# Adaptive-norm hybrid block: gMLP, convolution and windowed attention with output projection

A Trainium2 kernel in Tile, and a series of changes to it. Each change is traced through the code, then its result is given.

The kernel computes modulation vectors from `w_ada`, normalises 17 token tiles and transposes them into fp16 pairs `h_hi` and `h_lo`, and projects them with split weights on the PE array. The loop over `BT` runs `tokproj` and `proj` for each token block, while `tick` pops entries of the FIFO list `side` between matmuls: weight preparation, `make_h` for the next block and `x_norm` for the one after. `flush()` empties that list at the end of each block. Later parts project values, run the convolution and windowed attention, and form the output. Each tag has a fixed number of slots, and the traces take `tc.manual_schedule()` to mean that each engine receives its instructions in the order of the code.

## The kernel

This version passes the check below. Parts that the changes do not touch are left out, as marked.

~~~python
from contextlib import ExitStack
import numpy as np
import concourse.bass as bass
import concourse.tile as tile
import concourse.bass_isa as bass_isa
from concourse import mybir
from concourse.masks import make_identity
from concourse._compat import with_exitstack
F32 = mybir.dt.float32
F32R = mybir.dt.float32r
F16 = mybir.dt.float16
BF16 = mybir.dt.bfloat16
I32 = mybir.dt.int32
AF = mybir.ActivationFunctionType
ALU = mybir.AluOpType
AX = mybir.AxisListType
PSUM = bass.MemoryType.PSUM
DRAM = bass.MemoryType.DRAM
P = 128
D = 1024
KB = 8
LAT = 2048
CTX = 128
TOK = LAT + CTX
NT = TOK // P
HEADS = 8
ALPHA = 2.0 ** 0.25
EPS = 1e-5
TILES = [(0, 512), (512, 512), (1024, 512), (1536, 512), (2048, 128)]
XA, BA, CA, GA, U0, V0, GB = 0, 256, 512, 768, 1024, 1280, 1536
Q0, K0, VV0, GC = 1792, 2304, 2816, 3328
PJ = 3
WA_BUFS = 14
PITCH = 32
RP = 800
RAWN = 528
RSL = 767
RSP = 1008
RB_ROW0 = [0, 4, 12, 20]
RB_NROW = [11, 15, 15, 12]
COL0 = [0, 8, 24, 32]
UNITS = [(rb, j) for rb in range(4) for j in range(4)]
MASK_OFF = [0, 3 * 352, 3 * (352 + 480)]
MASK_N = 3 * (352 + 480 + 384)
def window_masks():
    import ml_dtypes
    m = np.full((P, MASK_N), -1e30, np.float32)
    for rb, rk in ((0, 0), (1, 1), (3, 2)):
# ... lines 49 to 59 left out
def hybrid_step(ctx: ExitStack, tc: tile.TileContext, x_prompt, x_sample, cache_k, cache_v, c, c_ctx,
# ... lines 61 to 63 left out
    V, S, G, PE, SP = nc.vector, nc.scalar, nc.gpsimd, nc.tensor, nc.sync
    def open_pool(name, bufs=1, **kw):
        g = tc.tile_pool(name=name, bufs=bufs, **kw)
        return g, g.__enter__()
    def close_pool(g):
        g.__exit__(None, None, None)
    ctx.enter_context(tc.manual_schedule())
    dram = ctx.enter_context(tc.tile_pool(name="scr", bufs=1, space=DRAM))
    rp_d = dram.tile([HEADS, RP], F32, name="rp_d")
    rs_d = dram.tile([HEADS, P, RSP], F32, name="rs_d")
    v_d = dram.tile([LAT, 4, 256], F16, name="v_d")
    y_d = dram.tile([8, P, TOK], F32, name="y_d")
    g_d = dram.tile([4, D], F32, name="g_d")
    cons = ctx.enter_context(tc.tile_pool(name="cons", bufs=1, side="left"))
    wr = ctx.enter_context(tc.tile_pool(name="wr", bufs=3, side="left"))
    wst = ctx.enter_context(tc.tile_pool(name="wst", bufs=1, side="left"))
    brA = ctx.enter_context(tc.tile_pool(name="brA", bufs=1, side="left"))
    tmpA = ctx.enter_context(tc.tile_pool(name="tmpA", bufs=1, side="left"))
    yst = ctx.enter_context(tc.tile_pool(name="yst", bufs=2, side="left"))
    ident = cons.tile([P, P], F32, name="ident")
    make_identity(nc, ident)
    scal = cons.tile([P, 320], F32, name="scal")
    ncol = [0]
    def col(n=1):
        i = ncol[0]
        ncol[0] += n
        assert ncol[0] <= 320
        return scal[:, i:i + n]
    def pow2(bound, floor, n=1):
        b, inv, s = col(n), col(n), col(n)
        V.tensor_scalar(out=b, in0=bound, scalar1=floor, scalar2=None, op0=ALU.max)
        V.tensor_scalar(out=b.bitcast(I32), in0=b.bitcast(I32), scalar1=0x7F800000, scalar2=None,
                        op0=ALU.bitwise_and)
        V.tensor_scalar(out=inv, in0=b, scalar1=2.0 ** -14, scalar2=None, op0=ALU.mult)
        V.reciprocal(out=s, in_=inv)
        return s, inv
    def mul(*xs, const=None):
        o = col()
        if len(xs) == 1:
            V.tensor_scalar(out=o, in0=xs[0], scalar1=const, scalar2=None, op0=ALU.mult)
        else:
            V.tensor_scalar(out=o, in0=xs[0], scalar1=xs[1], scalar2=1.0 if const is None else const,
                            op0=ALU.mult, op1=ALU.mult)
        return o
    def all_max(x, n=1):
        o = col(n)
        G.partition_all_reduce(o, x, P, bass_isa.ReduceOp.absmax)
        return o
    def rsqrt(v, y, t):
        V.tensor_scalar(out=t.bitcast(I32), in0=v.bitcast(I32), scalar1=1, scalar2=None,
                        op0=ALU.logical_shift_right)
        V.tensor_scalar(out=y.bitcast(I32), in0=t.bitcast(I32), scalar1=-1, scalar2=0x5F3759DF,
                        op0=ALU.mult, op1=ALU.add)
        for _ in range(3):
            V.tensor_tensor(out=t, in0=y, in1=y, op=ALU.mult)
            V.scalar_tensor_tensor(out=t, in0=t, scalar=-0.5, in1=v, op0=ALU.mult, op1=ALU.mult)
            V.scalar_tensor_tensor(out=y, in0=t, scalar=1.5, in1=y, op0=ALU.add, op1=ALU.mult)
    def w_dma(pool, c0, n, tag):
        st = pool.tile([P, KB, n], F32, name="wstage", tag=tag)
        SP.dma_start(out=st, in_=w_in[0, :, c0:c0 + n].rearrange("(k p) f -> p k f", p=P))
        return dict(st=st)
    def w_max(*ds):
        am = col(len(ds))
        for i, d in enumerate(ds):
            V.tensor_reduce(out=am[:, i:i + 1], in_=d["st"], op=ALU.max, apply_absolute_value=True, axis=AX.XY)
        am = all_max(am, len(ds))
        s, inv = pow2(am, 1e-30, len(ds))
        for i, d in enumerate(ds):
            d["am"], d["s"], d["inv"] = am[:, i:i + 1], s[:, i:i + 1], inv[:, i:i + 1]
    def w_split(d, w, pool_engine):
        st, s = d.pop("st"), d["s"]
        if pool_engine:
            G.tensor_scalar(out=st, in0=st, scalar1=s, scalar2=1.0, op0=ALU.mult, op1=ALU.mult)
            S.activation(out=w[:, 0], in_=st, func=AF.Copy)
            G.tensor_tensor(out=w[:, 1], in0=st, in1=w[:, 0], op=ALU.subtract)
        else:
            S.activation(out=w[:, 0], in_=st, func=AF.Copy, scale=s)
            V.scalar_tensor_tensor(out=w[:, 1], in0=st, scalar=s, in1=w[:, 0], op0=ALU.mult, op1=ALU.subtract)
        d["w"] = w
    def w_scale(d):
        d["c"] = mul(d["inv"], inv_h)
    conv_sb = cons.tile([P, 2, 3], F32, name="conv_sb")
    xg, xp = open_pool("xphase", side="right")
    mg, modp = open_pool("modp", side="left")
    pg, bps = open_pool("bps", bufs=2, space=PSUM)
    def src_rows(i):
        return x_sample[0, i * P:(i + 1) * P, :] if i < NT - 1 else x_prompt[0]
    xn_t = {}
    def x_load(i):
        xt = xp.tile([P, D], F32, name="xt", bufs=8)
        SP.dma_start(out=xt, in_=src_rows(i))
        xn_t[i] = xt
    def x_stats(i, mv):
        st = xp.tile([P, 2, 6], F32, name="bst", bufs=2)
        for q in range(2):
            V.bn_stats(out=st[:, q, :], in_=xn_t[i][:, q * 512:(q + 1) * 512])
        V.bn_aggr(out=mv[:, 0:2], in_=st)
    def ln_chain(mv):
        V.tensor_scalar(out=mv[:, :, 1], in0=mv[:, :, 1], scalar1=EPS, scalar2=None, op0=ALU.add)
        rsqrt(mv[:, :, 1], mv[:, :, 2], mv[:, :, 3])
        V.scalar_tensor_tensor(out=mv[:, :, 3], in0=mv[:, :, 0], scalar=-1.0, in1=mv[:, :, 2], op0=ALU.mult, op1=ALU.mult)
    def x_chain(mv):
        v, y, t = mv[:, :, 1], mv[:, :, 2], mv[:, :, 3]
        V.tensor_scalar(out=v, in0=v, scalar1=EPS, scalar2=None, op0=ALU.add)
        V.tensor_scalar(out=t.bitcast(I32), in0=v.bitcast(I32), scalar1=1, scalar2=None, op0=ALU.logical_shift_right)
        V.tensor_scalar(out=y.bitcast(I32), in0=t.bitcast(I32), scalar1=-1, scalar2=0x5F3759DF, op0=ALU.mult, op1=ALU.add)
        for _ in range(3):
            G.tensor_tensor(out=t, in0=y, in1=y, op=ALU.mult)
            G.tensor_tensor(out=t, in0=t, in1=v, op=ALU.mult)
            G.tensor_scalar(out=t, in0=t, scalar1=-0.5, scalar2=1.5, op0=ALU.mult, op1=ALU.add)
            G.tensor_tensor(out=y, in0=y, in1=t, op=ALU.mult)
        G.tensor_tensor(out=t, in0=mv[:, :, 0], in1=y, op=ALU.mult)
        G.tensor_scalar(out=t, in0=t, scalar1=-1.0, scalar2=0.0, op0=ALU.mult, op1=ALU.add)
    def x_norm(i, mv):
        S.activation(out=xn_t[i], in_=xn_t[i], func=AF.Identity, scale=mv[:, 2:3], bias=mv[:, 3:4])
    sc = modp.tile([P, KB, 2], F32, name="sc")
    sct = modp.tile([P, KB, 2], F32, name="sct")
    SP.dma_start(out=sc[:, :, 0], in_=c[0].rearrange("(k p) -> p k", p=P))
    SP.dma_start(out=sc[:, :, 1], in_=c_ctx.rearrange("(k p) -> p k", p=P))
    bt = modp.tile([16, P], F32, name="bt")
    SP.dma_start(out=bt, in_=b_ada[0, 0:2 * D].rearrange("(b p) -> b p", p=P))
    S.activation(out=sct, in_=sc, func=AF.Tanh, scale=0.5)
    V.tensor_scalar(out=sct, in0=sct, scalar1=0.5, scalar2=0.5, op0=ALU.mult, op1=ALU.add)
    V.tensor_tensor(out=sc, in0=sc, in1=sct, op=ALU.mult)
    sc4 = cons.tile([P, KB, 4], F32R, name="sc4")
    S.activation(out=sc4[:, :, 0:2], in_=sc, func=AF.Copy)
    V.tensor_tensor(out=sc4[:, :, 2:4], in0=sc, in1=sc4[:, :, 0:2].bitcast(F32), op=ALU.subtract)
    wB = {}
    UG = {"u0": U0, "g0": GB, "u1": U0 + P, "g1": GB + P}
    was = {}
    def ada_dma(part, k):
        was[part, k] = modp.tile([P, D], F32, name="wa", bufs=WA_BUFS)
        SP.dma_start(out=was[part, k], in_=w_ada[0, k * P:(k + 1) * P, part * D:(part + 1) * D])
    for k in range(KB):
        ada_dma(0, k)
        if k == 0:
            x_load(NT - 1)
    wB["v"] = w_dma(brA, V0, 256, "z")
    x_load(0)
    for k in range(KB):
        ada_dma(1, k)
        if k == 5:
            wB["u0"] = w_dma(wr, UG["u0"], P, "wring")
        elif k == 6:
            wB["g0"] = w_dma(wr, UG["g0"], P, "wring")
    x_load(1)
    wB["u1"] = w_dma(wr, UG["u1"], P, "wring")
    wB["g1"] = w_dma(wst, UG["g1"], P, "wstage")
    wsp = xp.tile([P, 4, P], F32, name="wsp", tag="hf", bufs=2)
    SP.dma_start(out=wsp, in_=w_sp[0].rearrange("g p q -> p g q"))
    gln = xp.tile([P, 256], F32, name="gln")
    bln = xp.tile([P, 256], F32, name="bln")
    SP.dma_start(out=gln, in_=gln_g[0:1, :].broadcast_to([P, 256]))
    SP.dma_start(out=bln, in_=gln_b[0:1, :].broadcast_to([P, 256]))
    bsb = xp.tile([P, 2, P], F32, name="bsb")
# ... lines 219 to 223 left out
    modT_ps = bps.tile([P, 3, 16], F32, name="modT_ps", tag="vps")
    PE.transpose(modT_ps[:, 2, :], bt, ident[0:16, 0:16])
    bT = modp.tile([P, 16], F32, name="bT")
    V.tensor_copy(bT, modT_ps[:, 2, :])
    V.tensor_scalar(out=bT[:, 8:16], in0=bT[:, 8:16], scalar1=1.0, scalar2=None, op0=ALU.add)
    modT = cons.tile([P, 16, 2], F32, name="modT")
    mvp = modp.tile([P, 2, 4], F32, name="mvp")
    tp16 = []
    m4s = {}
    def mod_part(part):
        m4 = m4s[part]
        mT = modT_ps[:, part, :].rearrange("p (b m) -> p b m", m=2)
        for b in range(8):
            PE.transpose(mT[:, b, :], m4[:, b // 4, (b % 4) * P:(b % 4) * P + P], ident[0:2, 0:2])
        sl = slice(8 * part, 8 * part + 8)
        V.tensor_tensor(out=modT[:, sl], in0=mT, in1=bT[:, sl].rearrange("p (b o) -> p b o", o=1).to_broadcast([P, 8, 2]), op=ALU.add)
    for part in range(2):
        ps = [bps.tile([P, 512], F32, name="m4ps", tag=t, bufs=b) for t, b in ((("pj", 3), ("pj", 3)), (("pj", 3), ("sps", 1)))[part]]
        for k in range(KB):
            for g in range(2):
                PE.matmul(out=ps[g][0:2, :], lhsT=sc[:, k, :], rhs=was[part, k][:, g * 512:(g + 1) * 512],
                          start=(k == 0), stop=(k == KB - 1))
            if (part, k) == (0, 2):
                x_stats(NT - 1, mvp[:, 0])
                ln_chain(mvp[:, 0:1])
                x_norm(NT - 1, mvp[:, 0])
            if (part, k) == (1, 1):
                mod_part(0)
                w_max(wB["v"])
                w_split(wB["v"], xp.tile([P, 2, KB, 256], F16, name="wB", bufs=4), False)
            if (part, k) == (1, 4):
                x_stats(0, mvp[:, 1])
                ln_chain(mvp[:, 1:2])
                x_norm(0, mvp[:, 1])
                for h in range(2):
                    tp = bps.tile([P, 512], F32, name="tp", tag="tp")
                    for j in range(4):
                        PE.transpose(tp[:, j * P:(j + 1) * P], xn_t[NT - 1][:, (4 * h + j) * P:(4 * h + j + 1) * P], ident)
                    tp16.append(tp)
        m4s[part] = modp.tile([2, 2, 512], F32, name="m4", bufs=2)
        S.activation(out=m4s[part][:, 0], in_=ps[0][0:2, :], func=AF.Copy)
        V.tensor_copy(m4s[part][:, 1], ps[1][0:2, :])
    mod_part(1)
    mm = col(2)
    V.tensor_reduce(out=mm[:, 0:1], in_=modT[:, 0:8, :], op=ALU.max, apply_absolute_value=True, axis=AX.XY)
    V.tensor_reduce(out=mm[:, 1:2], in_=modT[:, 8:16, :], op=ALU.max, apply_absolute_value=True, axis=AX.XY)
    mm = all_max(mm, 2)
    b1, b2 = col(), col()
    V.scalar_tensor_tensor(out=b1, in0=mm[:, 1:2], scalar=32.0, in1=mm[:, 0:1], op0=ALU.mult, op1=ALU.add)
    s_h, inv_h = pow2(b1, 1e-20)
    V.tensor_scalar(out=modT, in0=modT, scalar1=s_h, scalar2=None, op0=ALU.mult)
    close_pool(mg)
    hg, hp_ = open_pool("hp", side="left")
    h_hi = hp_.tile([P, KB, TOK], F16, name="h_hi")
    h_lo = hp_.tile([P, KB, TOK], F16, name="h_lo")
    def transposed(t0, n, k0, g):
        tp = bps.tile([P, 512], F32, name="tp", tag="tp")
        for k in range(k0, k0 + g):
            for i in range(n // P):
                o = (k - k0) * n + i * P
                PE.transpose(tp[:, o:o + P], xn_t[t0 // P + i][:, k * P:(k + 1) * P], ident)
        return tp
    def make_h(t0, n, k0, g, tp=None):
        m = 0 if t0 < LAT else 1
        if tp is None:
            tp = transposed(t0, n, k0, g)
        hf = xp.tile([P, 512], F32, name="hf", bufs=2)
        for k in range(k0, k0 + g):
            a = slice((k - k0) * n, (k - k0 + 1) * n)
            S.activation(out=hf[:, a], in_=tp[:, a], func=AF.Identity, scale=modT[:, 8 + k, m:m + 1],
                         bias=modT[:, k, m:m + 1])
        hv = hf[:, 0:g * n].rearrange("p (g n) -> p g n", g=g)
        hi = h_hi[:, k0:k0 + g, t0:t0 + n]
        V.tensor_copy(hi, hv)
        G.tensor_tensor(out=h_lo[:, k0:k0 + g, t0:t0 + n], in0=hv, in1=hi, op=ALU.subtract)
    side = []
    acc = [0.0]
    period = [1e9]
    def tick(ns):
        if not side:
            return
        acc[0] += ns
        while side and acc[0] >= period[0]:
            acc[0] -= period[0]
            side.pop(0)()
    def flush():
        while side:
            side.pop(0)()
    def proj(ps, w, mov, n):
        for k in range(KB):
            for i, (a, b) in enumerate(((0, h_hi), (0, h_lo), (1, h_hi))):
                PE.matmul(out=ps, lhsT=w[:, a, k, :], rhs=mov(b, k), start=(k == 0 and i == 0),
                          stop=(k == KB - 1 and i == 2))
                tick(n / 2.4)
    def nat(t0, n):
        return lambda b, k: b[:, k, t0:t0 + n]
    def tokproj(ps, w, i):
        for k in range(KB):
            for q, (a, b) in enumerate(((h_hi, 0), (h_hi, 1), (h_lo, 0))):
                PE.matmul(out=ps, lhsT=a[:, k, i * P:(i + 1) * P], rhs=w[:, b, k, :],
                          start=(k == 0 and q == 0), stop=(k == KB - 1 and q == 2))
                tick(256 / 2.4)
    def gate(ps, wd, n, pool, nm):
        th = pool.tile([P, 512], F32, name=nm, tag=nm)
        S.activation(out=th[:, :n], in_=ps, func=AF.Tanh, scale=wd["ch"])
        V.scalar_tensor_tensor(out=th[:, :n], in0=th[:, :n], scalar=1.0, in1=ps, op0=ALU.add, op1=ALU.mult)
        return th
    wV = []
    def dma_wv(p):
        wV.append(w_dma(brA, VV0 + 256 * p, 256, "z"))
    def split_wv(p):
        w_split(wV[p], xp.tile([P, 2, KB, 256], F16, name="wV", tag="wB", bufs=4), False)
        w_scale(wV[p])
    jobs = []
    for hp in range(4):
        jobs += [("q", hp, Q0 + P * hp), ("k", hp, K0 + P * hp), ("gc", hp, GC + P * hp)]
        cb = hp // 2
        if hp % 2 == 0:
            jobs += [("xa", cb, XA + P * cb), ("ca", cb, CA + P * cb)]
        else:
            jobs += [("ba", cb, BA + P * cb), ("ga", cb, GA + P * cb)]
    wj = {}
    def job_dma(n):
        if n < len(jobs):
            wj[n] = w_dma(wst, jobs[n][2], P, "wstage")
    def job_max(n):
        if n < len(jobs):
            w_max(wj[n])
    def job_split(n):
        if n < len(jobs):
            w_split(wj[n], wr.tile([P, 2, KB, P], F16, name="wring"), True)
            w_scale(wj[n])
    def skew_bias(h):
        SP.dma_start(out=bass.AP(tensor=rs_d.tensor, offset=rs_d.offset + h * P * RSP,
                                 ap=[[16 * RSP + 32, 8], [RSP + 1, 16], [1, RSL]]),
                     in_=bass.AP(tensor=rp_d.tensor, offset=rp_d.offset + h * RP, ap=[[0, 8], [0, 16], [1, RSL]]))
    V.tensor_tensor(out=b2, in0=mm[:, 1:2], in1=mm[:, 0:1], op=ALU.add)
    V.tensor_scalar(out=b2, in0=b2, scalar1=1024.0, scalar2=None, op0=ALU.mult)
    BT = [(LAT, 128), (0, 128), (128, 128), (256, 256), (512, 256), (768, 256), (1024, 512), (1536, 512)]
    wug = {"u": xp.tile([P, 2, KB, 256], F16, name="wB", bufs=4), "g": xp.tile([P, 2, KB, 256], F16, name="wB", bufs=4)}
    def prep_ug(cb):
        u, g = wB["u%d" % cb], wB["g%d" % cb]
        w_max(u, g)
        if cb == 0:
            for j in range(2):
                make_h(LAT, P, 4 * j, 4, tp16[j])
            w_scale(wB["v"])
        w_split(u, wug["u"][:, :, :, cb * P:cb * P + P], False)
        w_split(g, wug["g"][:, :, :, cb * P:cb * P + P], cb == 1)
        w_scale(u)
        w_scale(g)
        g["ch"] = mul(g["c"], const=0.5)
        g["cu"] = mul(g["ch"], u["c"])
    wspT = xp.tile([P, 4, P], F32, name="wspT")
    cv_sb = xp.tile([P, 512], F32, name="cv_sb")
    ckm = col(2)
    def prep_consts():
        wst_ps = bps.tile([P, 4, P], F32, name="wst_ps", tag="tp")
        for g in range(4):
            PE.transpose(wst_ps[:, g, :], wsp[:, g, :], ident)
        S.activation(out=wspT, in_=wst_ps, func=AF.Copy)
    def load_cache():
        SP.dma_start(out=conv_sb[:, 0, :], in_=conv_w[0, :, 0:P].rearrange("t p -> p t"))
        SP.dma_start(out=conv_sb[:, 1, :], in_=conv_w[0, :, P:2 * P].rearrange("t p -> p t"))
        SP.dma_start(out=cv_sb, in_=cache_v[0, 0].rearrange("t h d -> t (h d)"))
        ck_sb = tmpA.tile([P, 512], F32, name="ck_sb", tag="cvt", bufs=2)
        SP.dma_start(out=ck_sb, in_=cache_k[0, 0].rearrange("t h d -> t (h d)"))
        rp_sb = xp.tile([HEADS, RP], F32, name="rp_sb", tag="ug", bufs=2)
        G.memset(rp_sb, 0.0)
        SP.dma_start(out=rp_sb[:, 144:144 + 480].rearrange("h (r c) -> h r c", c=PITCH)[:, :, 0:31], in_=rpb[0])
        SP.dma_start(out=rp_d, in_=rp_sb)
        return ck_sb
    def cache_max(ck_sb):
        V.tensor_reduce(out=ckm[:, 0:1], in_=ck_sb, op=ALU.max, apply_absolute_value=True, axis=AX.X)
        V.tensor_reduce(out=ckm[:, 1:2], in_=cv_sb, op=ALU.max, apply_absolute_value=True, axis=AX.X)
    def spatial(t0, n, vln, ug):
        for cb in range(2):
            sps = bps.tile([P, 512], F32, name="sps", tag="sps", bufs=1)
            for i in range(n // P):
                for g in range(2):
                    PE.matmul(out=sps[64 * g:64 * g + 64, i * P:(i + 1) * P],
                              lhsT=vln[i][:, cb * P + 64 * g:cb * P + 64 * g + 64],
                              rhs=wspT[:, 2 * cb + g, :], start=True, stop=True)
            yb = yst.tile([P, 512], F32, name="yb", tag="yst")
            for i in range(n // P):
                V.tensor_tensor(out=yb[:, i * P:(i + 1) * P], in0=sps[:, i * P:(i + 1) * P], in1=bsb[:, cb, :], op=ALU.add)
            V.scalar_tensor_tensor(out=yb[:, :n], in0=yb[:, :n], scalar=wB["g%d" % cb]["cu"], in1=ug[:, cb, :n],
                                   op0=ALU.mult, op1=ALU.mult)
            SP.dma_start(out=y_d[2 + cb, :, t0:t0 + n], in_=yb[:, :n])
    prep_ug(0)
    pend = []
    for ti, (t0, n) in enumerate(BT):
        nb = n // P
        xs = [(BT[ti + 2][0] + i * P) // P for i in range(BT[ti + 2][1] // P)] if ti + 2 < len(BT) else []
        for i in {0: (7,), 1: (8,), 2: (9,), 3: (10, 11), 4: (12, 13), 5: (14, 15)}.get(ti, ()):
            x_load(i)
        if ti == 2:
            ck_sb = load_cache()
        if ti == 3:
            side.append(lambda: cache_max(ck_sb))
            dma_wv(0)
        if ti == 5:
            side.append(lambda: w_max(wV[0]))
            side.append(lambda: split_wv(0))
            side.append(lambda: dma_wv(1))
        if ti == 6:
            job_dma(0)
            side.append(lambda: w_max(wV[1]))
        if ti + 1 < len(BT):
            n0, nn = BT[ti + 1]
            gk = 512 // nn
            for k in range(0, KB, gk):
                side.append(lambda k=k, n0=n0, nn=nn, gk=gk: make_h(n0, nn, k, gk))
        if xs:
            mx = xp.tile([P, 4, 4], F32, name="mx", bufs=2)
            for j, i in enumerate(xs):
                side.append(lambda i=i, mx=mx, j=j: x_stats(i, mx[:, j]))
            side.append(lambda mx=mx, m=len(xs): x_chain(mx[:, 0:m]))
            for j, i in enumerate(xs):
                side.append(lambda i=i, mx=mx, j=j: x_norm(i, mx[:, j]))
        if ti + 1 < len(BT):
            est = 24 * nb * 107 + 96 * n / 2.4
            period[0] = max(500.0, (est - 1500.0) / len(side))
            acc[0] = 0.5 * period[0]
        mv = xp.tile([P, 4, 4], F32, name="mv", bufs=2)
        vraw = xp.tile([P, 4, 256], F32, name="vraw", bufs=2)
        for i in range(nb):
            vps = bps.tile([P, 256], F32, name="vps", tag="vps")
            tokproj(vps, wB["v"]["w"], t0 // P + i)
            S.activation(out=vraw[:, i], in_=vps, func=AF.Copy, scale=wB["v"]["c"])
            if ti == 0:
                prep_ug(1)
                prep_consts()
            st = xp.tile([P, 6], F32, name="bst2", bufs=2)
            V.bn_stats(out=st, in_=vraw[:, i])
            V.bn_aggr(out=mv[:, i, 0:2], in_=st)
        ln_chain(mv[:, 0:nb])
        vln = []
        for i in range(nb):
            vl = vraw[:, i]
            G.tensor_scalar(out=vl, in0=vl, scalar1=mv[:, i, 2:3], scalar2=mv[:, i, 3:4], op0=ALU.mult, op1=ALU.add)
            G.tensor_tensor(out=vl, in0=vl, in1=gln, op=ALU.mult)
            G.tensor_tensor(out=vl, in0=vl, in1=bln, op=ALU.add)
            vln.append(vl)
        if ti == 7:
            side.append(lambda: split_wv(1))
        ug = xp.tile([P, 2, 512], F32, name="ug", bufs=2)
        for cb in range(2):
            ups = bps.tile([P, 512], F32, name="ups", tag="pj", bufs=3)
            proj(ups[:, :n], wug["u"][:, :, :, cb * P:cb * P + P], nat(t0, n), n)
            gps = bps.tile([P, 512], F32, name="gps", tag="pj", bufs=3)
            proj(gps[:, :n], wug["g"][:, :, :, cb * P:cb * P + P], nat(t0, n), n)
            th = gate(gps[:, :n], wB["g%d" % cb], n, tmpA, "th")
            V.tensor_tensor(out=ug[:, cb, :n], in0=ups[:, :n], in1=th[:, :n], op=ALU.mult)
        if pend:
            spatial(*pend.pop())
        pend.append((t0, n, vln, ug))
        flush()
    gps4 = [bps.tile([4, 512], F32, name="gp%d" % g, tag="tp") for g in range(2)]
    gws = {}
    def gate_dma(k):
        if k < KB:
            gws[k] = xp.tile([P, D], F32, name="wa", tag="xt", bufs=8)
            SP.dma_start(out=gws[k], in_=w_ada[0, k * P:(k + 1) * P, 2 * D:3 * D])
    def gate_block(k):
        if k > 0:
            ws = gws.pop(k - 1)
            for g in range(2):
                for q in range(2):
                    PE.matmul(out=gps4[g], lhsT=sc4[:, k - 1, :], rhs=ws[q][:, g * 512:(g + 1) * 512],
                              start=(k == 1 and q == 0), stop=(k == KB and q == 1))
        if k < KB:
            wh = xp.tile([P, D], F32R, name="wah", tag="xt", bufs=8)
            wl = xp.tile([P, D], F32R, name="wal", tag="xt", bufs=8)
            S.activation(out=wh, in_=gws[k], func=AF.Copy)
            V.tensor_tensor(out=wl, in0=gws[k], in1=wh.bitcast(F32), op=ALU.subtract)
            gws[k] = wh, wl
        gate_dma(k + 2)
    def gate_end():
        gba = xp.tile([4, D], F32, name="gba", tag="xt", bufs=8)
        G.memset(gba, 0.0)
        SP.dma_start(out=gba[0:2], in_=b_ada[0:1, 2 * D:3 * D].broadcast_to([2, D]))
        for g in range(2):
            V.tensor_tensor(out=gba[:, g * 512:(g + 1) * 512], in0=gps4[g], in1=gba[:, g * 512:(g + 1) * 512], op=ALU.add)
        SP.dma_start(out=g_d, in_=gba)
    gate_dma(0)
    gate_dma(1)
    for k in range(KB + 1):
        side.append(lambda k=k: gate_block(k))
    side.append(gate_end)
    side.append(lambda: job_max(0))
    side.append(lambda: job_split(0))
    side.append(lambda: job_dma(1))
    for h in range(HEADS):
        side.append(lambda h=h: skew_bias(h))
    side.append(lambda: job_max(1))
    side.append(lambda: job_split(1))
    side.append(lambda: job_dma(2))
    acc[0] = 0.0
    period[0] = 3000.0
    cam = all_max(ckm, 2)
    v_ctx = cons.tile([P, 4, 256], F16, name="v_ctx")
    v_pr = cons.tile([P, 4, 256], F16, name="v_pr")
    inv_v = []
    def bound(am):
        b = col()
        V.tensor_scalar(out=b, in0=am, scalar1=b2, scalar2=1.02, op0=ALU.mult, op1=ALU.mult)
        return b
    def prep_v(p):
        b = bound(wV[p]["am"])
        V.tensor_tensor(out=b, in0=b, in1=cam[:, 1:2], op=ALU.max)
        s_v, iv = pow2(b, 1.0)
        inv_v.append(iv)
        wV[p]["cv"] = mul(wV[p]["c"], s_v)
        hv = v_ctx[:, 2 * p:2 * p + 2, :]
        cvs = cv_sb[:, 256 * p:256 * p + 256].rearrange("t (a b) -> t a b", a=2)
        S.activation(out=hv[:, :, 0:P], in_=cvs, func=AF.Copy, scale=s_v)
        V.scalar_tensor_tensor(out=hv[:, :, P:256], in0=cvs, scalar=s_v, in1=hv[:, :, 0:P], op0=ALU.mult, op1=ALU.subtract)
    prep_v(0)
    prep_v(1)
    for p in range(2):
        cv = wV[p]["cv"]
        for i in range(NT):
            if p == 0 and i == 1:
                spatial(*pend.pop())
            vps = bps.tile([P, 256], F32, name="vvps", tag="vps")
            tokproj(vps, wV[p]["w"], i)
            if i < NT - 1:
                vt = xp.tile([P, 2, 256], F16, name="vt", bufs=3)
# ... lines 553 to 559 left out
            else:
                nv = xp.tile([P, 256], F32, name="nv", tag="hf", bufs=2)
# ... lines 562 to 568 left out
    QS = ap.tile([P, 2, TOK], F16, name="QS")
    KH = ap.tile([P, 2, TOK + CTX], F16, name="KH")
    KL = ap.tile([P, 2, TOK + CTX], F16, name="KL")
    VW = ap.tile([P, 8, 4, 256], F16, name="VW")
    sgc = ap.tile([P, TOK], F32, name="sgc")
    TB = ap.tile([P, 4, 608], F32, name="TB")
    PH = ap.tile([P, 3, 2 * 640], F16, name="PH")
    msk = ap.tile([P, MASK_N], BF16, name="msk")
# ... lines 577 to 579 left out
    z = brA.tile([P, 2180], F32, name="z", tag="z")
    G.memset(z, 0.0)
    def zr(t0, n):
        o = 1 if t0 < LAT else 2
        return z[:, t0 + o:t0 + o + n]
    def unit_view(b, k, rb):
        return b[:, k, rb * 512:(rb + 1) * 512].rearrange("p (r j c) -> p j r c", r=8, j=4)
    def qmov(t0, n):
        if t0 < LAT:
            return lambda b, k: unit_view(b, k, t0 // 512)
        return nat(t0, n)
    def gather_v(hp):
        for j in range(4):
            for r in range(4):
                src = bass.AP(tensor=v_d.tensor, offset=v_d.offset + (r * 64 + COL0[j]) * 1024 + hp * 256,
                              ap=[[1024, 32], [4 * 64 * 1024, 8], [1, 256]])
                SP.dma_start(out=VW[r * 32:(r + 1) * 32, :, j, :], in_=src)
    raws = {}
    def load_raw(hp):
        for h in range(2):
            r = ap.tile([P, RAWN], F32, name="raw%d" % h)
            SP.dma_start(out=r, in_=rs_d[2 * hp + h, :, 239:239 + RAWN])
            raws[h] = r
    st_ = {}
    def scale_raw(sig):
        for h in range(2):
            G.tensor_scalar(out=raws[h], in0=raws[h], scalar1=sig, scalar2=1.0, op0=ALU.mult, op1=ALU.mult)
    def tslot(u):
        rb, j = UNITS[u]
        return 2 * ((rb * 3 + (0, 1, 1, 2)[j]) % 2)
    def make_tables(u):
        if u >= 16:
            return
        rb, j = UNITS[u]
        if j == 2:
            return
        n = 32 * RB_NROW[rb]
        off = 144 + (0 if rb == 0 else -128) + (0, -8, -8, -16)[j]
        mo = MASK_OFF[(0, 1, 1, 2)[rb]] + n * (0, 1, 1, 2)[j]
        for h in range(2):
            G.tensor_tensor(out=TB[:, tslot(u) + h, P:P + n], in0=raws[h][:, off:off + n],
                            in1=msk[:, mo:mo + n], op=ALU.add)
    class Attn:
        def __init__(self, hp):
            self.hp = hp
            self.k = 0
            self.p = {}
            self.pt = {}
            self.ys = None
            self.ph = 0
        def left(self):
            return self.k < 2 * 19
        def step(self):
            k, half = divmod(self.k, 2)
            self.k += 1
            if half == 0:
                if k < 17:
                    self.scores(k)
                    make_tables(k + 1)
            else:
                if k >= 2:
                    self.values(k - 2)
                if k < 17:
                    self.split(k)
        def scores(self, u):
            sp = []
            for h in range(2):
                s = aps.tile([P, 2, 512], F32, name="s", tag="s", bufs=2)
# ... lines 648 to 664 left out
            for h in range(2):
                s, n = sp[h]
                pt = ap.tile([P, 608], F32, name="pt", bufs=3)
                sm = ap.tile([P, 4], F32, name="sm", bufs=8)
# ... lines 669 to 679 left out
        def split(self, u):
# ... lines 681 to 689 left out
            for pt, sm, n in pr:
# ... lines 691 to 696 left out
                t = ap.tile([P, 10, P], F16, name="ptr", bufs=4)
# ... lines 698 to 700 left out
        def values(self, u):
            t, nch, n = self.pt.pop(u)
            hp = self.hp
            o = aps.tile([P, P], F32, name="o", tag="o")
# ... lines 705 to 715 left out
            if u < 16:
                rb, j = UNITS[u]
                if j == 0:
                    self.ys = yst.tile([P, 8, 64], F32, name="yc", tag="yst")
# ... lines 720 to 724 left out
            else:
                ys = yst.tile([P, P], F32, name="yp", tag="yst")
# ... lines 727 to 729 left out
    def open_out():
        close_pool(ag)
        post["og"], post["op"] = open_pool("outp", side="right")
        post["wo"] = post["op"].tile([P, 2, KB, D], F32R, name="wo")
        wo_dma(0)
        wo_dma(1)
    def wo_dma(k):
        if k < KB:
            post[k] = post["op"].tile([P, D], F32, name="wos", tag="wos", bufs=2)
            SP.dma_start(out=post[k], in_=w_out[0, k * P:(k + 1) * P, :])
    def wo_split(k):
        st = post.pop(k)
        wo = post["wo"]
        S.activation(out=wo[:, 0, k, :], in_=st, func=AF.Copy)
        V.tensor_tensor(out=wo[:, 1, k, :], in0=st, in1=wo[:, 0, k, :].bitcast(F32), op=ALU.subtract)
        wo_dma(k + 2)
    later = []
    cidx = 0
    while cidx < len(jobs):
# ... lines 749 to 764 left out
        if kind == "ba":
# ... lines 766 to 769 left out
            def conv(ti):
# ... lines 771 to 774 left out
                ct = tmpA.tile([P, 512], F32, name="cvt", bufs=2)
                for q in range(3):
                    o = ct if q == 0 else tmpA.tile([P, 512], F32, name="c2")
# ... lines 778 to 783 left out
        for ti, (t0, n) in enumerate(TILES):
            if kind == "ba":
                p1 = aps.tile([P, 512], F32, name="p1", tag="pj", bufs=PJ)
# ... lines 787 to 790 left out
                p2 = aps.tile([P, 512], F32, name="p2", tag="pj", bufs=PJ)
                proj(p2[:, :n], wg_["w"], nat(t0, n), n)
                th = gate(p2[:, :n], wg_, n, tmpA, "th")
                ya = yst.tile([P, 512], F32, name="ya", tag="yst")
# ... lines 795 to 804 left out
            ps = aps.tile([P, 512], F32, name="pj", tag="pj", bufs=PJ)
# ... lines 806 to 815 left out
            elif kind == "k":
# ... lines 817 to 822 left out
                if ti == 0:
                    cps = aps.tile([P, P], F32, name="cps", tag="o")
# ... lines 825 to 830 left out
                if ti == 4:
                    rng = (2048, TOK + CTX)
                    kp = tmpA.tile([P, P], F32, name="kp", tag="th")
                    S.activation(out=kp, in_=ps, func=AF.Copy, scale=wd["c"])
                    def put_k(kp=kp, idx=idx):
                        kps = aps.tile([P, P], F32, name="kps", tag="o")
                        PE.transpose(kps, kp, ident)
                        kpt = tmpA.tile([P, P], F32, name="kpt", tag="c2")
                        S.activation(out=kpt, in_=kps, func=AF.Copy)
                        SP.dma_start(out=new_k[0, 0, :, 2 * idx:2 * idx + 2, :].rearrange("t h d -> t (h d)"), in_=kpt)
# ... lines 841 to 860 left out
            if kind == "q" and ti == 3:
                ckt = tmpA.tile([P, P], F32, name="ckt", tag="c2")
# ... lines 863 to 893 left out
    gam = o2.tile([P, D], F32, name="gam")
    bet = o2.tile([P, D], F32, name="bet")
# ... lines 896 to 898 left out
    for m in range(2):
        g_ = o2.tile([P, D], F32, name="gt%d" % m)
        SP.dma_start(out=g_, in_=g_d[m:m + 1, :].broadcast_to([P, D]))
        g2 = o2.tile([P, D], F32, name="g2", tag="r", bufs=3)
# ... lines 903 to 906 left out
    def out_load(i):
        if i >= NT:
            return
        yf = op_.tile([P, 8, P], F32, name="yf", tag="wos", bufs=2)
        SP.dma_start(out=yf, in_=y_d[:, :, i * P:(i + 1) * P].rearrange("f p t -> p f t"))
        xts[i] = o2.tile([P, D], F32, name="xr", bufs=3)
        SP.dma_start(out=xts[i], in_=src_rows(i))
        yhs[i] = yf
    def out_split(i):
        if i >= NT:
            return
        yf = yhs[i]
        yh = op_.tile([P, 2, 8, P], F32R, name="yh", bufs=2)
        S.activation(out=yh[:, 0], in_=yf, func=AF.Copy)
        V.tensor_tensor(out=yh[:, 1], in0=yf, in1=yh[:, 0].bitcast(F32), op=ALU.subtract)
        yhs[i] = yh
# ... lines 923 to 925 left out
    for i in range(NT):
# ... lines 927 to 929 left out
        ps = ops.tile([P, 2, 512], F32, name="ps")
# ... lines 931 to 935 left out
        r = o2.tile([P, D], F32, name="r", bufs=3)
        st = o2.tile([P, 2, 6], F32, name="ost", bufs=2)
# ... lines 938 to 943 left out
        mv = o2.tile([P, 6], F32, name="omv", bufs=2)
# ... lines 945 to 956 left out
_INS = ['x_prompt', 'x_sample', 'cache_k', 'cache_v', 'c', 'c_ctx', 'w_ada', 'b_ada', 'w_in', 'conv_w',
        'gmlp_ln_g', 'gmlp_ln_b', 'w_spatial', 'b_spatial', 'rpb', 'w_out', 'ln_g', 'ln_b']
_OUTS = [((1, 128, 1024), 'float32'), ((1, 2048, 1024), 'float32'),
         ((1, 1, 128, 8, 64), 'float32'), ((1, 1, 128, 8, 64), 'float32')]
def kernel(**inputs):
# ... lines 962 to 970 left out
    for name, a in vals.items():
        arrays[f"in_{name}_dram"] = a
        args.append(nc.dram_tensor(f"in_{name}_dram", a.shape, _mybir.dt.from_np(a.dtype), kind="ExternalInput").ap())
    for i, (shape, dtype) in enumerate(_OUTS):
        dt = _mybir.dt.from_np(_np.dtype(dtype))
        args.append(nc.dram_tensor(f"out_{i}_dram", shape, dt, kind="ExternalOutput").ap())
# ... lines 977 to 981 left out
~~~

## The check

Each version is built for the chip and then run in the instruction-level simulator with its race detector on. The run must end, and the outputs must be finite and agree with the reference within bounds. A version can fail by a data race (a PSUM bank conflict among them), a semaphore race, a deadlock, NaN or inf, wrong values, a read of memory that it has not written, or a refusal by the build. The simulator fills memory that was never written with NaN and refuses most reads of bytes that still belong to an earlier tile. Tile gives a tile its slot at its first write; tiles of one tag take their slots in the order in which the code first writes them, while other ready work may be reordered; a deadlock over slots is found when the kernel is built.

## Change 1, to the kernel above

~~~diff
--- before.py
+++ after.py
@@ -202,10 +202,8 @@
     x_load(0)
     for k in range(KB):
         ada_dma(1, k)
-        if k == 5:
-            wB["u0"] = w_dma(wr, UG["u0"], P, "wring")
-        elif k == 6:
-            wB["g0"] = w_dma(wr, UG["g0"], P, "wring")
+    for nm in ("u0", "g0"):
+        wB[nm] = w_dma(wr, UG[nm], P, "wring")
     x_load(1)
     wB["u1"] = w_dma(wr, UG["u1"], P, "wring")
     wB["g1"] = w_dma(wst, UG["g1"], P, "wstage")
@@ -229,14 +227,6 @@
     modT = cons.tile([P, 16, 2], F32, name="modT")
     mvp = modp.tile([P, 2, 4], F32, name="mvp")
     tp16 = []
-    m4s = {}
-    def mod_part(part):
-        m4 = m4s[part]
-        mT = modT_ps[:, part, :].rearrange("p (b m) -> p b m", m=2)
-        for b in range(8):
-            PE.transpose(mT[:, b, :], m4[:, b // 4, (b % 4) * P:(b % 4) * P + P], ident[0:2, 0:2])
-        sl = slice(8 * part, 8 * part + 8)
-        V.tensor_tensor(out=modT[:, sl], in0=mT, in1=bT[:, sl].rearrange("p (b o) -> p b o", o=1).to_broadcast([P, 8, 2]), op=ALU.add)
     for part in range(2):
         ps = [bps.tile([P, 512], F32, name="m4ps", tag=t, bufs=b) for t, b in ((("pj", 3), ("pj", 3)), (("pj", 3), ("sps", 1)))[part]]
         for k in range(KB):
@@ -247,8 +237,7 @@
                 x_stats(NT - 1, mvp[:, 0])
                 ln_chain(mvp[:, 0:1])
                 x_norm(NT - 1, mvp[:, 0])
-            if (part, k) == (1, 1):
-                mod_part(0)
+            if (part, k) == (1, 0):
                 w_max(wB["v"])
                 w_split(wB["v"], xp.tile([P, 2, KB, 256], F16, name="wB", bufs=4), False)
             if (part, k) == (1, 4):
@@ -260,10 +249,14 @@
                     for j in range(4):
                         PE.transpose(tp[:, j * P:(j + 1) * P], xn_t[NT - 1][:, (4 * h + j) * P:(4 * h + j + 1) * P], ident)
                     tp16.append(tp)
-        m4s[part] = modp.tile([2, 2, 512], F32, name="m4", bufs=2)
-        S.activation(out=m4s[part][:, 0], in_=ps[0][0:2, :], func=AF.Copy)
-        V.tensor_copy(m4s[part][:, 1], ps[1][0:2, :])
-    mod_part(1)
+        m4 = modp.tile([2, 2, 512], F32, name="m4", bufs=2)
+        S.activation(out=m4[:, 0], in_=ps[0][0:2, :], func=AF.Copy)
+        V.tensor_copy(m4[:, 1], ps[1][0:2, :])
+        mT = modT_ps[:, part, :].rearrange("p (b m) -> p b m", m=2)
+        for b in range(8):
+            PE.transpose(mT[:, b, :], m4[:, b // 4, (b % 4) * P:(b % 4) * P + P], ident[0:2, 0:2])
+        sl = slice(8 * part, 8 * part + 8)
+        V.tensor_tensor(out=modT[:, sl], in0=mT, in1=bT[:, sl].rearrange("p (b o) -> p b o", o=1).to_broadcast([P, 8, 2]), op=ALU.add)
     mm = col(2)
     V.tensor_reduce(out=mm[:, 0:1], in_=modT[:, 0:8, :], op=ALU.max, apply_absolute_value=True, axis=AX.XY)
     V.tensor_reduce(out=mm[:, 1:2], in_=modT[:, 8:16, :], op=ALU.max, apply_absolute_value=True, axis=AX.XY)
@@ -426,7 +419,7 @@
             side.append(lambda: w_max(wV[0]))
             side.append(lambda: split_wv(0))
             side.append(lambda: dma_wv(1))
-        if ti == 6:
+        if ti == 5:
             job_dma(0)
             side.append(lambda: w_max(wV[1]))
         if ti + 1 < len(BT):
@@ -434,30 +427,29 @@
             gk = 512 // nn
             for k in range(0, KB, gk):
                 side.append(lambda k=k, n0=n0, nn=nn, gk=gk: make_h(n0, nn, k, gk))
-        if xs:
-            mx = xp.tile([P, 4, 4], F32, name="mx", bufs=2)
-            for j, i in enumerate(xs):
-                side.append(lambda i=i, mx=mx, j=j: x_stats(i, mx[:, j]))
-            side.append(lambda mx=mx, m=len(xs): x_chain(mx[:, 0:m]))
-            for j, i in enumerate(xs):
-                side.append(lambda i=i, mx=mx, j=j: x_norm(i, mx[:, j]))
+        mv = xp.tile([P, 8, 4], F32, name="mv", bufs=2)
+        for j, i in enumerate(xs):
+            side.append(lambda i=i, mv=mv, j=nb + j: x_norm(i, mv[:, j]))
         if ti + 1 < len(BT):
             est = 24 * nb * 107 + 96 * n / 2.4
-            period[0] = max(500.0, (est - 1500.0) / len(side))
+            period[0] = max(700.0, (est - 3500.0) / len(side))
             acc[0] = 0.5 * period[0]
-        mv = xp.tile([P, 4, 4], F32, name="mv", bufs=2)
         vraw = xp.tile([P, 4, 256], F32, name="vraw", bufs=2)
-        for i in range(nb):
-            vps = bps.tile([P, 256], F32, name="vps", tag="vps")
-            tokproj(vps, wB["v"]["w"], t0 // P + i)
-            S.activation(out=vraw[:, i], in_=vps, func=AF.Copy, scale=wB["v"]["c"])
-            if ti == 0:
-                prep_ug(1)
-                prep_consts()
-            st = xp.tile([P, 6], F32, name="bst2", bufs=2)
-            V.bn_stats(out=st, in_=vraw[:, i])
-            V.bn_aggr(out=mv[:, i, 0:2], in_=st)
-        ln_chain(mv[:, 0:nb])
+        for i in range(max(nb, len(xs))):
+            if i < nb:
+                vps = bps.tile([P, 256], F32, name="vps", tag="vps")
+                tokproj(vps, wB["v"]["w"], t0 // P + i)
+                S.activation(out=vraw[:, i], in_=vps, func=AF.Copy, scale=wB["v"]["c"])
+                if ti == 0:
+                    prep_ug(1)
+                    prep_consts()
+            if i < len(xs):
+                x_stats(xs[i], mv[:, nb + i])
+            if i < nb:
+                st = xp.tile([P, 6], F32, name="bst2", bufs=2)
+                V.bn_stats(out=st, in_=vraw[:, i])
+                V.bn_aggr(out=mv[:, i, 0:2], in_=st)
+        ln_chain(mv[:, 0:nb + len(xs)])
         vln = []
         for i in range(nb):
             vl = vraw[:, i]
~~~

The change loads `u0` and `g0` after the second `ada_dma` loop, inlines `mod_part`, moves `job_dma(0)` to `ti == 5`, and folds `x_stats` and the reciprocal square root for the block after next into the main loop's `mv` and `ln_chain`. Two things are to be checked: whether every queued `x_norm` is popped only after `ln_chain` has filled its `mv` columns, and whether `w_max(wV[1])` runs after `dma_wv(1)`.

`tick` starts at half a period, so entry m of `side` leaves at (m − 0.5) periods. Each `tokproj` adds 24 × 256/2.4 = 2560, and `ln_chain(mv[:, 0:nb + len(xs)])` follows all `nb` of them. `x_norm` entries are appended last. The first one leaves in block 0 at 2.5 × 1396 = 3490 and in block 1 at 2.5 × 1047 = 2617. In block 2 it leaves at 4.5 × 700 = 3150. All three exceed 2560. Blocks 3, 4 and 5 give 9331, 6680 and 9278 against 5120, and blocks 6 and 7 queue none. `x_stats` fills columns `nb + i` inside the same loop, so every `x_norm` follows its `ln_chain`.

At `ti == 5` the list receives `w_max(wV[0])`, `split_wv(0)`, `dma_wv(1)`, then `w_max(wV[1])`. `side.pop(0)` keeps that order, and `wV[1]` is looked up only when popped, after its append. The single `z` slot is last read by `split_wv(0)`, ahead of that load. `job_dma(0)` reuses the `wstage` slot that `prep_ug(1)` consumed in block 0.

Verdict: it passes the check.

Result: the version passed the check.

## Change 2, on top of change 1

~~~diff
--- before.py
+++ after.py
@@ -162,18 +162,6 @@
         V.tensor_scalar(out=mv[:, :, 1], in0=mv[:, :, 1], scalar1=EPS, scalar2=None, op0=ALU.add)
         rsqrt(mv[:, :, 1], mv[:, :, 2], mv[:, :, 3])
         V.scalar_tensor_tensor(out=mv[:, :, 3], in0=mv[:, :, 0], scalar=-1.0, in1=mv[:, :, 2], op0=ALU.mult, op1=ALU.mult)
-    def x_chain(mv):
-        v, y, t = mv[:, :, 1], mv[:, :, 2], mv[:, :, 3]
-        V.tensor_scalar(out=v, in0=v, scalar1=EPS, scalar2=None, op0=ALU.add)
-        V.tensor_scalar(out=t.bitcast(I32), in0=v.bitcast(I32), scalar1=1, scalar2=None, op0=ALU.logical_shift_right)
-        V.tensor_scalar(out=y.bitcast(I32), in0=t.bitcast(I32), scalar1=-1, scalar2=0x5F3759DF, op0=ALU.mult, op1=ALU.add)
-        for _ in range(3):
-            G.tensor_tensor(out=t, in0=y, in1=y, op=ALU.mult)
-            G.tensor_tensor(out=t, in0=t, in1=v, op=ALU.mult)
-            G.tensor_scalar(out=t, in0=t, scalar1=-0.5, scalar2=1.5, op0=ALU.mult, op1=ALU.add)
-            G.tensor_tensor(out=y, in0=y, in1=t, op=ALU.mult)
-        G.tensor_tensor(out=t, in0=mv[:, :, 0], in1=y, op=ALU.mult)
-        G.tensor_scalar(out=t, in0=t, scalar1=-1.0, scalar2=0.0, op0=ALU.mult, op1=ALU.add)
     def x_norm(i, mv):
         S.activation(out=xn_t[i], in_=xn_t[i], func=AF.Identity, scale=mv[:, 2:3], bias=mv[:, 3:4])
     sc = modp.tile([P, KB, 2], F32, name="sc")
@@ -350,19 +338,18 @@
         SP.dma_start(out=bass.AP(tensor=rs_d.tensor, offset=rs_d.offset + h * P * RSP,
                                  ap=[[16 * RSP + 32, 8], [RSP + 1, 16], [1, RSL]]),
                      in_=bass.AP(tensor=rp_d.tensor, offset=rp_d.offset + h * RP, ap=[[0, 8], [0, 16], [1, RSL]]))
+    for j in range(2):
+        make_h(LAT, P, 4 * j, 4, tp16[j])
+    w_scale(wB["v"])
     V.tensor_tensor(out=b2, in0=mm[:, 1:2], in1=mm[:, 0:1], op=ALU.add)
     V.tensor_scalar(out=b2, in0=b2, scalar1=1024.0, scalar2=None, op0=ALU.mult)
-    BT = [(LAT, 128), (0, 128), (128, 128), (256, 256), (512, 256), (768, 256), (1024, 512), (1536, 512)]
+    BT = [(LAT, 128), (0, 128), (128, 128), (256, 256), (512, 512), (1024, 512), (1536, 512)]
     wug = {"u": xp.tile([P, 2, KB, 256], F16, name="wB", bufs=4), "g": xp.tile([P, 2, KB, 256], F16, name="wB", bufs=4)}
     def prep_ug(cb):
         u, g = wB["u%d" % cb], wB["g%d" % cb]
         w_max(u, g)
-        if cb == 0:
-            for j in range(2):
-                make_h(LAT, P, 4 * j, 4, tp16[j])
-            w_scale(wB["v"])
         w_split(u, wug["u"][:, :, :, cb * P:cb * P + P], False)
-        w_split(g, wug["g"][:, :, :, cb * P:cb * P + P], cb == 1)
+        w_split(g, wug["g"][:, :, :, cb * P:cb * P + P], False)
         w_scale(u)
         w_scale(g)
         g["ch"] = mul(g["c"], const=0.5)
@@ -389,6 +376,7 @@
     def cache_max(ck_sb):
         V.tensor_reduce(out=ckm[:, 0:1], in_=ck_sb, op=ALU.max, apply_absolute_value=True, axis=AX.X)
         V.tensor_reduce(out=ckm[:, 1:2], in_=cv_sb, op=ALU.max, apply_absolute_value=True, axis=AX.X)
+    prep_ug(0)
     def spatial(t0, n, vln, ug):
         for cb in range(2):
             sps = bps.tile([P, 512], F32, name="sps", tag="sps", bufs=1)
@@ -403,12 +391,12 @@
             V.scalar_tensor_tensor(out=yb[:, :n], in0=yb[:, :n], scalar=wB["g%d" % cb]["cu"], in1=ug[:, cb, :n],
                                    op0=ALU.mult, op1=ALU.mult)
             SP.dma_start(out=y_d[2 + cb, :, t0:t0 + n], in_=yb[:, :n])
-    prep_ug(0)
     pend = []
+    nxt = {1: mvp[:, 1:2]}
     for ti, (t0, n) in enumerate(BT):
         nb = n // P
         xs = [(BT[ti + 2][0] + i * P) // P for i in range(BT[ti + 2][1] // P)] if ti + 2 < len(BT) else []
-        for i in {0: (7,), 1: (8,), 2: (9,), 3: (10, 11), 4: (12, 13), 5: (14, 15)}.get(ti, ()):
+        for i in {1: range(7, 8), 3: range(8, 12), 4: range(12, 16)}.get(ti, ()):
             x_load(i)
         if ti == 2:
             ck_sb = load_cache()
@@ -457,7 +445,7 @@
             G.tensor_tensor(out=vl, in0=vl, in1=gln, op=ALU.mult)
             G.tensor_tensor(out=vl, in0=vl, in1=bln, op=ALU.add)
             vln.append(vl)
-        if ti == 7:
+        if ti == 6:
             side.append(lambda: split_wv(1))
         ug = xp.tile([P, 2, 512], F32, name="ug", bufs=2)
         for cb in range(2):
@@ -467,8 +455,8 @@
             proj(gps[:, :n], wug["g"][:, :, :, cb * P:cb * P + P], nat(t0, n), n)
             th = gate(gps[:, :n], wB["g%d" % cb], n, tmpA, "th")
             V.tensor_tensor(out=ug[:, cb, :n], in0=ups[:, :n], in1=th[:, :n], op=ALU.mult)
-        if pend:
-            spatial(*pend.pop())
+            if cb == 0 and pend:
+                spatial(*pend.pop())
         pend.append((t0, n, vln, ug))
         flush()
     gps4 = [bps.tile([4, 512], F32, name="gp%d" % g, tag="tp") for g in range(2)]
~~~

The change cuts `BT` to seven blocks, regroups `x_load`, moves the prompt `make_h` ahead of `prep_ug(0)`, calls `spatial` between column blocks, and deletes `x_chain`. Two things are to be checked: whether each `x_norm` in `side` still pops after the `ln_chain` that writes its `mv` columns, and whether each `x_load` takes an `xt` slot whose transposes are already issued.

Entry m of `side` leaves at (m − 0.5) periods, and each `tokproj` before `ln_chain` adds 2560. Block 0 holds two `make_h` and one `x_norm`: 2.5 × 1396 = 3490 against 2560. Block 1 gives 2.5 × 1047 = 2617 against 2560, and block 2 gives 4.5 × 700 = 3150 against 2560. In block 3 nine entries stand in front: 9.5 × 913 = 8679 against 5120. In block 4 eight do: 8.5 × 2271 = 19303 against 10240. Every `x_norm` therefore follows its `ln_chain`.

Tag `xt` has 8 slots for the 17 tiles of `x_load`, so nine of these loads reuse one: 7, 8–11 and 12–15. Before block 1, tile 16 was transposed into `tp16`. Before block 3, `flush()` has issued `make_h` for tiles 0 to 3, and before block 4 for tiles 4 to 7. That releases nine tiles in time.

`split_wv(1)` now enters at `ti == 6`, the last block, after its `tokproj` calls, so the `wB["v"]` slot can be released for it. `spatial` still reads the previous block's finished `vln` and `ug`, whose tags have 2 slots each.

Verdict: it passes the check.

Result: the version passed the check.

## Change 3, on top of change 1

~~~diff
--- before.py
+++ after.py
@@ -202,8 +202,10 @@
     x_load(0)
     for k in range(KB):
         ada_dma(1, k)
-    for nm in ("u0", "g0"):
-        wB[nm] = w_dma(wr, UG[nm], P, "wring")
+        if k == 5:
+            wB["u0"] = w_dma(wr, UG["u0"], P, "wring")
+        elif k == 6:
+            wB["g0"] = w_dma(wr, UG["g0"], P, "wring")
     x_load(1)
     wB["u1"] = w_dma(wr, UG["u1"], P, "wring")
     wB["g1"] = w_dma(wst, UG["g1"], P, "wstage")
@@ -227,6 +229,14 @@
     modT = cons.tile([P, 16, 2], F32, name="modT")
     mvp = modp.tile([P, 2, 4], F32, name="mvp")
     tp16 = []
+    m4s = {}
+    def mod_part(part):
+        m4 = m4s[part]
+        mT = modT_ps[:, part, :].rearrange("p (b m) -> p b m", m=2)
+        for b in range(8):
+            PE.transpose(mT[:, b, :], m4[:, b // 4, (b % 4) * P:(b % 4) * P + P], ident[0:2, 0:2])
+        sl = slice(8 * part, 8 * part + 8)
+        V.tensor_tensor(out=modT[:, sl], in0=mT, in1=bT[:, sl].rearrange("p (b o) -> p b o", o=1).to_broadcast([P, 8, 2]), op=ALU.add)
     for part in range(2):
         ps = [bps.tile([P, 512], F32, name="m4ps", tag=t, bufs=b) for t, b in ((("pj", 3), ("pj", 3)), (("pj", 3), ("sps", 1)))[part]]
         for k in range(KB):
@@ -237,7 +247,8 @@
                 x_stats(NT - 1, mvp[:, 0])
                 ln_chain(mvp[:, 0:1])
                 x_norm(NT - 1, mvp[:, 0])
-            if (part, k) == (1, 0):
+            if (part, k) == (1, 1):
+                mod_part(0)
                 w_max(wB["v"])
                 w_split(wB["v"], xp.tile([P, 2, KB, 256], F16, name="wB", bufs=4), False)
             if (part, k) == (1, 4):
@@ -249,14 +260,10 @@
                     for j in range(4):
                         PE.transpose(tp[:, j * P:(j + 1) * P], xn_t[NT - 1][:, (4 * h + j) * P:(4 * h + j + 1) * P], ident)
                     tp16.append(tp)
-        m4 = modp.tile([2, 2, 512], F32, name="m4", bufs=2)
-        S.activation(out=m4[:, 0], in_=ps[0][0:2, :], func=AF.Copy)
-        V.tensor_copy(m4[:, 1], ps[1][0:2, :])
-        mT = modT_ps[:, part, :].rearrange("p (b m) -> p b m", m=2)
-        for b in range(8):
-            PE.transpose(mT[:, b, :], m4[:, b // 4, (b % 4) * P:(b % 4) * P + P], ident[0:2, 0:2])
-        sl = slice(8 * part, 8 * part + 8)
-        V.tensor_tensor(out=modT[:, sl], in0=mT, in1=bT[:, sl].rearrange("p (b o) -> p b o", o=1).to_broadcast([P, 8, 2]), op=ALU.add)
+        m4s[part] = modp.tile([2, 2, 512], F32, name="m4", bufs=2)
+        S.activation(out=m4s[part][:, 0], in_=ps[0][0:2, :], func=AF.Copy)
+        V.tensor_copy(m4s[part][:, 1], ps[1][0:2, :])
+    mod_part(1)
     mm = col(2)
     V.tensor_reduce(out=mm[:, 0:1], in_=modT[:, 0:8, :], op=ALU.max, apply_absolute_value=True, axis=AX.XY)
     V.tensor_reduce(out=mm[:, 1:2], in_=modT[:, 8:16, :], op=ALU.max, apply_absolute_value=True, axis=AX.XY)
~~~

The change puts the `u0` and `g0` loads back inside the second `ada_dma` loop and restores `mod_part`, calling it for part 0 at `(1, 1)` and for part 1 after the loop. Two things are to be checked: whether `m4s[0]` is filled before `mod_part(0)` transposes it, and whether those transposes into `modT_ps` leave the open accumulations in `ps` intact.

`m4s[part]` is created and filled by `S.activation(out=m4s[part][:, 0], ...)` and `V.tensor_copy(m4s[part][:, 1], ...)` after the `k` loop of its part. `mod_part(0)` is called at `(1, 1)`, one part later, and `mod_part(1)` stands after both parts. Tag `m4` has 2 slots for 2 tiles. Each transpose thus reads a half that an earlier line has written, and Tile orders PE behind both copies.

At `(1, 1)` the two tiles of `ps` for part 1, tags `pj` and `sps`, are open from `start=(k == 0)` to `stop=(k == KB - 1)`. `modT_ps` has tag `vps`; PSUM tiles are padded to a bank, and `[P, 512]` F32 fills one. The Trainium skill's PSUM page limits clearing of written-bits to the bank that holds the output, so the open sums keep theirs.

The loads of `u0` and `g0` queue behind `ada_dma(1, 5)` and `ada_dma(1, 6)`. The latter is the fifteenth tile for 14 `wa` slots and for its slot waits only for the first matmuls of part 0, whose inputs were loaded earlier.

Verdict: it passes the check.

Result: the version passed the check.

## Change 4, on top of change 2

~~~diff
--- before.py
+++ after.py
@@ -403,7 +403,7 @@
         if ti == 3:
             side.append(lambda: cache_max(ck_sb))
             dma_wv(0)
-        if ti == 5:
+        if ti == 4:
             side.append(lambda: w_max(wV[0]))
             side.append(lambda: split_wv(0))
             side.append(lambda: dma_wv(1))
~~~

The change queues `w_max(wV[0])`, `split_wv(0)` and `dma_wv(1)` in block 4 instead of block 5. Two things are to be checked: whether the `wB` and `z` slots these entries need are released by work that does not wait on them, and whether block 4's `x_norm` entries, now behind three more in `side`, still pop after `ln_chain` writes their `mv` columns.

Tag `wB` has four slots. Before block 4 three are taken: `wB["v"]["w"]`, `wug["u"]` and `wug["g"]`. `split_wv(0)` creates the fourth tile, so its first write waits for no release. Tag `z` has one slot. `dma_wv(0)` filled it at `ti == 3`, and its readers are the reduction in `w_max(wV[0])` and the two instructions of `split_wv(0)`. Both entries pop ahead of `dma_wv(1)`, which therefore waits only on work already issued. `w_max(wV[1])` is queued one block later. The fifth `wB` tile still comes from `split_wv(1)` at `ti == 6`, after the last `tokproj` on `wB["v"]["w"]`.

Block 4 now queues 3 weight entries, 8 `make_h` and 4 `x_norm`, 15 in all. The estimate is 30752, so the period is 27252 / 15 = 1816.8. The first `x_norm` is entry 12 and leaves at 11.5 × 1816.8 = 20893. The four `tokproj` calls before `ln_chain` add 4 × 2560 = 10240, enough for six pops. All four `x_norm` entries leave after `ln_chain` has written their columns.

Verdict: it passes the check.

Result: the version passed the check.

## Change 5, on top of change 2

~~~diff
--- before.py
+++ after.py
@@ -403,13 +403,14 @@
         if ti == 3:
             side.append(lambda: cache_max(ck_sb))
             dma_wv(0)
-        if ti == 5:
+        if ti == 4:
             side.append(lambda: w_max(wV[0]))
             side.append(lambda: split_wv(0))
             side.append(lambda: dma_wv(1))
         if ti == 5:
             job_dma(0)
             side.append(lambda: w_max(wV[1]))
+            side.append(lambda: split_wv(1))
         if ti + 1 < len(BT):
             n0, nn = BT[ti + 1]
             gk = 512 // nn
@@ -445,8 +446,6 @@
             G.tensor_tensor(out=vl, in0=vl, in1=gln, op=ALU.mult)
             G.tensor_tensor(out=vl, in0=vl, in1=bln, op=ALU.add)
             vln.append(vl)
-        if ti == 6:
-            side.append(lambda: split_wv(1))
         ug = xp.tile([P, 2, 512], F32, name="ug", bufs=2)
         for cb in range(2):
             ups = bps.tile([P, 512], F32, name="ups", tag="pj", bufs=3)
~~~

The change queues `w_max(wV[0])`, `split_wv(0)` and `dma_wv(1)` in block 4, and queues `split_wv(1)` in block 5 directly after `w_max(wV[1])`. Two things are to be checked: whether `dma_wv(1)` has issued its load before `w_max(wV[1])` reads it, and whether `split_wv(1)` can get one of the four `wB` slots without waiting on work that itself waits behind it.

`dma_wv(1)` is queued in block 4, and `flush()` at the end of that block pops whatever is left. `w_max(wV[1])` enters `side` in block 5, so the load is issued before the reduction that reads it.

`split_wv(1)` creates the fifth `wB` tile for four slots: `wB["v"]`, `wug["u"]`, `wug["g"]` and `wV[0]` hold them. `wB["v"]["w"]` is read by every `tokproj` of blocks 5 and 6, `wug` by their `proj` calls, and `wV[0]` by the later value loop. Block 5 has 10 entries, a period of 27252 / 10 = 2725. The split is entry 2 and pops at 1.5 × 2725 = 4088, inside the `tokproj` of `i == 1`, which covers 2560 to 5120.

Its `S.activation(out=w[:, 0], ...)` now waits for a slot. The copy of `vps` for `i == 1` into `vraw` stands behind it on the Scalar engine, whose queue the Trainium skill's PSUM page calls strict FIFO. Tiles `i == 1` and `i == 2` hold both `vps` slots, so `i == 3` cannot start. `wB["v"]` needs that `tokproj` to finish before it is released, which closes the circle.

Verdict: it deadlocks.

Result: the version deadlocked.

~~~text
DeadlockException: Deadlock detected!
Tile wV_1748 (needed by I-1749, InstActivation from kernel.py::140) is waiting for a slot of tag 'wB' of pool 'xphase' (bufs=4); all of that tag's slots are held by wB_244, wB_333, wB_334, wV_1361.
Tile vps_1803 (needed by I-1804, InstMatmult from kernel.py::304) is waiting for a slot of tag 'vps' (without tag= or offset=, a tile's tag is its name) of pool 'bps' (bufs=2); all of that tag's slots are held by vps_1732, vps_1765.
If the tiles on a line above must be live at the same time, raise bufs= for their tag or give some of them another tag.
  line 956, in kernel: with _tile.TileContext(nc) as tc:
~~~

## Change 6, on top of change 2

~~~diff
--- before.py
+++ after.py
@@ -162,6 +162,18 @@
         V.tensor_scalar(out=mv[:, :, 1], in0=mv[:, :, 1], scalar1=EPS, scalar2=None, op0=ALU.add)
         rsqrt(mv[:, :, 1], mv[:, :, 2], mv[:, :, 3])
         V.scalar_tensor_tensor(out=mv[:, :, 3], in0=mv[:, :, 0], scalar=-1.0, in1=mv[:, :, 2], op0=ALU.mult, op1=ALU.mult)
+    def x_chain(mv):
+        v, y, t = mv[:, :, 1], mv[:, :, 2], mv[:, :, 3]
+        V.tensor_scalar(out=v, in0=v, scalar1=EPS, scalar2=None, op0=ALU.add)
+        V.tensor_scalar(out=t.bitcast(I32), in0=v.bitcast(I32), scalar1=1, scalar2=None, op0=ALU.logical_shift_right)
+        V.tensor_scalar(out=y.bitcast(I32), in0=t.bitcast(I32), scalar1=-1, scalar2=0x5F3759DF, op0=ALU.mult, op1=ALU.add)
+        for _ in range(3):
+            G.tensor_tensor(out=t, in0=y, in1=y, op=ALU.mult)
+            G.tensor_tensor(out=t, in0=t, in1=v, op=ALU.mult)
+            G.tensor_scalar(out=t, in0=t, scalar1=-0.5, scalar2=1.5, op0=ALU.mult, op1=ALU.add)
+            G.tensor_tensor(out=y, in0=y, in1=t, op=ALU.mult)
+        G.tensor_tensor(out=t, in0=mv[:, :, 0], in1=y, op=ALU.mult)
+        G.tensor_scalar(out=t, in0=t, scalar1=-1.0, scalar2=0.0, op0=ALU.mult, op1=ALU.add)
     def x_norm(i, mv):
         S.activation(out=xn_t[i], in_=xn_t[i], func=AF.Identity, scale=mv[:, 2:3], bias=mv[:, 3:4])
     sc = modp.tile([P, KB, 2], F32, name="sc")
@@ -403,7 +415,7 @@
         if ti == 3:
             side.append(lambda: cache_max(ck_sb))
             dma_wv(0)
-        if ti == 5:
+        if ti == 4:
             side.append(lambda: w_max(wV[0]))
             side.append(lambda: split_wv(0))
             side.append(lambda: dma_wv(1))
~~~

The change adds the `x_chain` definition back and queues `w_max(wV[0])`, `split_wv(0)` and `dma_wv(1)` in block 4 instead of block 5. Two things are to be checked: whether block 4's `x_norm` entries still pop after the `ln_chain` that fills their `mv` columns, and whether the `wB` and `z` slots taken by the moved entries are released by work that does not wait on them.

In block 4, `side` receives the three weight entries, eight `make_h` for `BT[5]` and four `x_norm`. With `est` at 30752 the period is (30752 − 3500) / 15 = 1816.8, and `acc[0]` starts at half of it. The `tokproj` calls before `ln_chain` add 10240, which pops six entries: the three weight entries and three `make_h`. The first `x_norm` is the twelfth and needs 20893. `ln_chain(mv[:, 0:nb + len(xs)])` has then covered columns 4 to 7. The restored `x_chain` has no caller, so these columns have no other writer of scale and bias.

`split_wv(0)` writes a `wB` tile while only `wB["v"]`, `wug["u"]` and `wug["g"]` are held, so the last of four slots is free for it. `dma_wv(1)` needs the single `z` slot, whose readers are `w_max(wV[0])` and `split_wv(0)`, popped first. Neither reader depends on the new load. `split_wv(1)`, the fifth `wB` tile, stays at `ti == 6` behind the last four `tokproj` calls on `wB["v"]`, whose completion releases it.

Verdict: it passes the check.

Result: the version passed the check.

## Change 7, to the kernel above

~~~diff
--- before.py
+++ after.py
@@ -465,7 +465,7 @@
             G.tensor_tensor(out=vl, in0=vl, in1=gln, op=ALU.mult)
             G.tensor_tensor(out=vl, in0=vl, in1=bln, op=ALU.add)
             vln.append(vl)
-        if ti == 7:
+        if ti == 6:
             side.append(lambda: split_wv(1))
         ug = xp.tile([P, 2, 512], F32, name="ug", bufs=2)
         for cb in range(2):
@@ -475,8 +475,8 @@
             proj(gps[:, :n], wug["g"][:, :, :, cb * P:cb * P + P], nat(t0, n), n)
             th = gate(gps[:, :n], wB["g%d" % cb], n, tmpA, "th")
             V.tensor_tensor(out=ug[:, cb, :n], in0=ups[:, :n], in1=th[:, :n], op=ALU.mult)
-        if pend:
-            spatial(*pend.pop())
+            if cb == 0 and pend:
+                spatial(*pend.pop())
         pend.append((t0, n, vln, ug))
         flush()
     gps4 = [bps.tile([4, 512], F32, name="gp%d" % g, tag="tp") for g in range(2)]
~~~

The change queues `split_wv(1)` in block 6 instead of block 7 and calls `spatial` for the pending block after the first column block rather than after both. Two things are to be checked: whether the pending `vln` and `ug` are complete and still allocated when `spatial` reads them, and whether `split_wv(1)` can get a `wB` slot without waiting on work that itself waits behind it.

`pend` holds the previous block's `vln` and `ug`. The GpSimd lines that finish `vln` and both writes of `ug` stand before `pend.append`. `vraw` and `ug` have 2 slots each, one for the previous block and one for the current, and `cb == 0` pops the entry once. Calling `spatial` earlier therefore reads complete, live tiles.

`BT` has eight blocks, and `flush()` ends block 6 with `split_wv(1)` issued. Its tile is the fifth of tag `wB`; the four slots belong to `wB["v"]`, `wug["u"]`, `wug["g"]` and `wV[0]`. Block 7 still reads the first three, and the later value loop reads `wV[0]`. Its `S.activation(out=w[:, 0], ...)` waits.

Block 7 has `nb` = 4. PE fills `vps` for `i == 0` and `i == 1`, both slots of that tag. Their copies into `vraw` are Scalar instructions behind the waiting one in a strict FIFO, so neither slot is freed. The `tokproj` of `i == 2` cannot write its `vps`, and `wB["v"]` is released only after `i == 3`. The split waits on that release, so nothing moves.

Verdict: it deadlocks.

Result: the version deadlocked.

~~~text
DeadlockException: Deadlock detected!
Tile wV_2306 (needed by I-2307, InstActivation from kernel.py::140) is waiting for a slot of tag 'wB' of pool 'xphase' (bufs=4); all of that tag's slots are held by wB_246, wB_318, wB_319, wV_1644.
Tile vps_2370 (needed by I-2371, InstMatmult from kernel.py::323) is waiting for a slot of tag 'vps' (without tag= or offset=, a tile's tag is its name) of pool 'bps' (bufs=2); all of that tag's slots are held by vps_2312, vps_2341.
If the tiles on a line above must be live at the same time, raise bufs= for their tag or give some of them another tag.
  line 977, in kernel: with _tile.TileContext(nc) as tc:
~~~
